# A change to a kernel

A Trainium2 kernel in Tile. Each change is traced through the code before it is run; then its result is given, and at the end why.

## The inputs

From the reference program:

~~~python
D_MODEL = 1024
BATCH = 1
SEQ = 256
DEPTH = 2
N_A_LAYERS = DEPTH // 2
N_B_LAYERS = DEPTH - N_A_LAYERS
MEM_TOKENS = 256
D_FF = 2816
HEAD_DIM = 64
MEM_HEADS = 4
MEM_WIDTH = MEM_HEADS * HEAD_DIM
MLSTM_HEADS = 4
MLSTM_HEAD_DIM = 192
MLSTM_WIDTH = MLSTM_HEADS * MLSTM_HEAD_DIM
MLSTM_CHUNK = 128
CONV_WIDTH = 4
DILATED_GROUPS = ((128, 1), (512, 4), (2048, 16))
HEADS_PER_GROUP = 4
N_DIL_HEADS = HEADS_PER_GROUP * len(DILATED_GROUPS)
DIL_WIDTH = N_DIL_HEADS * HEAD_DIM
A_IN_WIDTH = 4 * MLSTM_WIDTH + 2 * MLSTM_HEADS + MEM_WIDTH
B_IN_WIDTH = DIL_WIDTH + MEM_WIDTH
NUM_BUCKETS = 32
MAX_DISTANCE = 2048
RMS_EPS = 1e-6
NEG_INF = -1e30
ATTN_SCALE = HEAD_DIM ** -0.5
kernel_name = 'yoco_mlstm_dilated_macaron_hybrid'
_drawn_inputs = setup_inputs
def setup_inputs(seed: int = 0) -> dict:
    key = jax.random.key(seed)
    ks = iter(jax.random.split(key, 40))
    nrm = lambda shape, scale: jax.random.normal(next(ks), shape, jnp.float32) * scale
    gain = lambda shape: 1.0 + nrm(shape, 0.02)
    D, F = D_MODEL, D_FF
    return {
        'x': nrm((BATCH, SEQ, D), 1.0),
        'mem': nrm((BATCH, MEM_TOKENS, D), 1.0),
        'ffn1_norm': gain((DEPTH, D)),
        'ffn1_w_gate': nrm((DEPTH, D, F), D ** -0.5),
        'ffn1_w_up': nrm((DEPTH, D, F), D ** -0.5),
        'ffn1_w_down': nrm((DEPTH, F, D), F ** -0.5),
        'ffn2_norm': gain((DEPTH, D)),
        'ffn2_w_gate': nrm((DEPTH, D, F), D ** -0.5),
        'ffn2_w_up': nrm((DEPTH, D, F), D ** -0.5),
        'ffn2_w_down': nrm((DEPTH, F, D), F ** -0.5),
        'mix_norm': gain((DEPTH, D)),
        'mem_norm': gain((DEPTH, D)),
        'w_mem_kv': nrm((DEPTH, D, 2 * MEM_WIDTH), D ** -0.5),
        'mem_q_norm': gain((DEPTH, HEAD_DIM)),
        'mem_k_norm': gain((DEPTH, HEAD_DIM)),
        'a_w_in': nrm((N_A_LAYERS, D, A_IN_WIDTH), D ** -0.5),
        'a_conv': nrm((N_A_LAYERS, CONV_WIDTH, 2 * MLSTM_WIDTH), CONV_WIDTH ** -0.5),
        'a_gate_bias': jnp.concatenate([nrm((N_A_LAYERS, MLSTM_HEADS), 0.1),
                                        3.0 + nrm((N_A_LAYERS, MLSTM_HEADS), 0.5)], axis=-1),
        'a_h_norm': gain((N_A_LAYERS, MLSTM_HEADS, MLSTM_HEAD_DIM)),
        'a_w_out': nrm((N_A_LAYERS, MLSTM_WIDTH + MEM_WIDTH, D), (MLSTM_WIDTH + MEM_WIDTH) ** -0.5),
        'b_w_q': nrm((N_B_LAYERS, D, B_IN_WIDTH), D ** -0.5),
        'b_q_norm': gain((N_B_LAYERS, HEAD_DIM)),
        'b_w_out': nrm((N_B_LAYERS, DIL_WIDTH + MEM_WIDTH, D), (DIL_WIDTH + MEM_WIDTH) ** -0.5),
        'kv_norm': gain((D,)),
        'w_kv': nrm((D, 2 * DIL_WIDTH), D ** -0.5),
        'kv_k_norm': gain((HEAD_DIM,)),
        'rel_bias': nrm((NUM_BUCKETS, N_DIL_HEADS), 0.3),
    }
def setup_inputs(seed=0):
    import zlib
    import numpy as np
    out = dict(_drawn_inputs(seed))
    spreads = {}
    factors = {'ffn1_norm': 4.447,
     'ffn2_norm': 5.416,
     'mix_norm': 3.933,
     'mem_norm': 8.0,
     'mem_q_norm': 8.0,
     'mem_k_norm': 8.0,
     'a_h_norm': 6.461,
     'b_q_norm': 8.0,
     'kv_norm': 8.0,
     'kv_k_norm': 8.0,
     'rel_bias': 2.822}
    for name, (base, spread) in spreads.items():
        noise = np.random.default_rng([zlib.crc32(name.encode()), seed]).standard_normal(out[name].shape)
        drawn = base * np.exp(spread * noise) if base else spread * noise
        out[name] = __import__('jax').numpy.asarray(drawn.astype(out[name].dtype))
    for name, factor in factors.items():
        out[name] = (out[name] * factor).astype(out[name].dtype)
    return out
~~~

## The kernel

This version passes the check below. Parts that the changes do not touch are left out, as marked.

~~~python
from contextlib import ExitStack
import numpy as np
import concourse.bass as bass
import concourse.tile as tile
from concourse import mybir
F32 = mybir.dt.float32
F32R = mybir.dt.float32r
BF16 = mybir.dt.bfloat16
AF = mybir.ActivationFunctionType
ALU = mybir.AluOpType
AX = mybir.AxisListType
PSUM = bass.MemoryType.PSUM
DRAM = bass.MemoryType.DRAM
P = 128
D = 1024
NK = D // P
# ... lines 17 to 21 left out
DK = 192
MW = 768
# ... lines 24 to 33 left out
def turned(layer, which, b):
    return b < NB - 1 and ((layer, which) != (0, 1) or b > 1)
# ... lines 36 to 53 left out
PARTS = (("a", 0), ("b", 1), ("c", 3), ("d", 2))
# ... lines 55 to 57 left out
NEEDS = {1: "ab", 5: "c", 6: "", 2: "d", 7: "", 4: "", 3: ""}
FOLDED = {("kv",): 3, ("gu", 1, 1): 4, ("bq",): 5, ("mkv", 0): 7, ("mkv", 1): 8}
A_ORDER = (6, 7, 0, 1, 2, 3, 4, 5)
# ... lines 61 to 79 left out
def _stream():
    units = []
    def proj(key, name, index, cols, each):
        k = 0
        while k < NK:
            n = min(each, NK - k)
            width = n * sum(b - a for _, a, b in cols)
            units.append((key + (k,), (name, index, cols, k, n), width))
# ... lines 88 to 91 left out
    def single(key, name, index, lo, hi, kper):
        proj(key, None, index, ((name, lo, hi),), kper)
# ... lines 94 to 99 left out
    def ffn(layer, which):
        g, u, d = (f"ffn{which}_w_{s}" for s in ("gate", "up", "down"))
# ... lines 102 to 104 left out
        def dn(b):
            for c in range(2):
                rows = "turned" if turned(layer, which, b) else None
                units.append((("dn", layer, which, b, c), (d, layer, rows, 2 * b + c, 1), D))
        def st(b, m):
            for k in (0, 2):
                parts = tuple((layer, which, b, i, k) for n, i in PARTS if n in NEEDS[m])
                units.append((("st", layer, which, b, m, k), ("parts", layer, parts, k, 2), 1024))
        plan, left = _plan(layer, which)
        for step in plan:
            if step[0] == "memory":
                memory(MEMORY[layer, which, last])
            elif step[0] == "pre":
                c = next(order)
                units.append((("pre", c), ("b_w_out", 0, None, c, 1), D))
            else:
                last = step[1]
                {"gu": gu, "dn": dn, "st": st}[step[0]](*step[1:])
        gu(NB - 1)
        for b in left + [NB - 1]:
# ... lines 125 to 134 stand in the diff
        single(("kv", b), "w_kv", None, b * 512, (b + 1) * 512, 2)
    ffn(1, 1)
    for b in range(2):
        single(("bq", b), "b_q", None, b * 512, (b + 1) * 512, 2)
    rest = list(order)
    for c in B_ORDER:
        units.append((("bo", c), ("b_w_out", 0, None, c, 1) if c in rest else None, D))
    ffn(1, 2)
    return units
def _shared(units):
    parts = dict.fromkeys(p for _, src, _ in units if src and src[0] == "parts" for p in src[2])
    return [((layer, which, b, i, k),
             (None, layer, tuple((f"ffn{which}_w_{s}", (b + i % 2) * FB, (b + i % 2 + 1) * FB)
                                 for s in ("gate", "up")), k + i // 2 * 4, 2), 1024)
            for layer, which, b, i, k in parts]
def _pack(units, w):
    parts = []
    for _, src, _ in units + _shared(units):
        if src is None or src[0] == "parts":
            continue
        name, index, cols, k, n = src
        if cols is None or cols == "turned":
# ... lines 157 to 160 left out
            parts.append(a.reshape(-1))
            continue
        pieces = []
        for cname, lo, hi in cols:
            a = w[cname][index] if index is not None else w[cname]
            pieces.append(a[k * P:(k + n) * P, lo:hi].reshape(n, P, hi - lo))
        parts.append(np.concatenate(pieces, axis=2).transpose(1, 0, 2).reshape(-1))
    return np.concatenate(parts)
def _bucket(dist):
    max_exact = 16
    d_f = np.maximum(dist, 1).astype(np.float32)
    large = max_exact + (np.log(d_f / np.float32(max_exact)) / np.float32(np.log(2048 / max_exact))
                         * np.float32(16)).astype(np.int32)
    large = np.minimum(large, 31)
    return np.where(dist < max_exact, dist, large)
# ... lines 176 to 186 left out
    return np.concatenate([ident, tri, ones, hot, mask], axis=1)
# ... lines 188 to 192 left out
class _Model:
# ... lines 194 to 203 left out
        self.slots = {}
# ... lines 205 to 211 left out
        lo = ap.offset % a[0][0] if a[0][0] else ap.offset
# ... lines 213 to 219 left out
    def ready(self, ap, write=False, engine=None):
        name, lo, hi = self.span(ap)
        base, marks = self.marks.get(name, (0.0, ()))
# ... lines 223 to 225 left out
    def lag(self, before, engine, written=True):
# ... lines 227 to 229 left out
    def mark(self, ap, t, write, engine):
        name, lo, hi = self.span(ap)
        if name not in self.marks:
            return
        base, marks = self.marks[name]
        marks = [m for m in marks if not (lo <= m[0] and m[1] <= hi and m[2] <= t and write >= m[3])]
        self.marks[name] = (base, marks + [(lo, hi, t, write, engine)])
    def tile(self, key, bufs, t, bank=False):
        held = self.slots.setdefault(key, [])
        base = 0.0
        if len(held) >= bufs:
            old = held.pop(0)
            b, marks = self.marks.pop(old, (0.0, ()))
            base = max([b] + [m[2] + 0.2 for m in marks])
        held.append(t.tensor.name)
        if bank:
            self.banks.add(t.tensor.name)
        self.marks[t.tensor.name] = (base, [])
    def free(self, key, bufs):
        held = self.slots.get(key, [])
# ... lines 250 to 253 left out
    def product(self, columns, cycles, rows, outs, ins):
        window = 10.24 / 3
        at = max([self.ready(a, False, "tensor") for a in ins] +
# ... lines 257 to 264 left out
    def run(self, engine, cost, outs, ins, delay=0.0):
        at = max([self.ready(a, False, engine) for a in ins] +
# ... lines 267 to 325 left out
        self.model, self.pool, self.bufs = model, pool, bufs
        self.bank = space == PSUM
    def tile(self, shape, dtype, tag=None, bufs=None, name=None):
        kw = {k: v for k, v in (("tag", tag), ("bufs", bufs)) if v is not None}
        t = self.pool.tile(shape, dtype, name=name, **kw)
        self.model.tile((id(self), tag or name), bufs or self.bufs, t[:], self.bank)
        return t
# ... lines 333 to 336 left out
FREE = "free"
class _Chain:
    def __init__(self, steps, ready):
        self.steps, self.ready = steps, ready
        self.done, self.busy, self.free = False, False, False
class _Kernel:
# ... lines 343 to 349 left out
        self.offset = []
        off = 0
        for _, src, width in stored:
            self.offset.append(off)
            off += P * width if src and src[0] != "parts" else 0
        self.tiles = {}
# ... lines 356 to 360 left out
        self.raw = {}
        self.stored, self.slots, self.made, self.partp = {}, {}, {}, None
# ... lines 363 to 367 left out
        def pool(name, bufs=1, **kw):
# ... lines 369 to 376 left out
        self.work = pool("work", 2)
        self.mm = pool("mm", 2, space=PSUM)
        self.tp = pool("tp", 2, space=PSUM)
        self.acc = pool("acc", 4, space=PSUM)
        self.dram = pool("dram", space=DRAM)
        self.banks = {"tp": self.tp, "acc": self.acc}
        self.held = {"tp": 0, "acc": 0}
    def pool(self, ctx, name, bufs=1, **kw):
# ... lines 385 to 389 left out
    def spawn(self, steps):
        c = _Chain(steps, self.now)
        self.side.append(c)
        return c
# ... lines 394 to 423 left out
    def finish(self, *chains):
        for c in chains:
            while c is not None and not c.done:
                e = self.earliest() if not self.nested else c
                self.step(c if c.ready <= e.ready else e)
    def wait(self, *chains):
        for c in chains:
            while not c.done:
                self.model.latest = max(self.model.latest, c.ready + 0.01)
                yield
# ... lines 434 to 463 left out
        tiles = []
        for _ in range(n):
            tiles.append((yield from self.psum("acc", shape, name, True)))
# ... lines 467 to 470 left out
    def leaving(self, chain):
        def steps():
            yield from self.wait(chain)
            self.leave("tp")
        self.spawn(steps())
    def load_unit(self):
        i, self.loaded = self.loaded, self.loaded + 1
        src, width = self.units[i][1:]
        if src is None or src[0] == "parts":
            return
        raw = self.rawp.tile([P, 1024], F32, tag="raw", name=f"raw{i}")
# ... lines 482 to 485 left out
        self.raw[i] = raw
    def begin_parts(self, layer, which, plan, pool):
        self.partp, self.slots = pool, {}
# ... lines 489 to 493 left out
    def part_ready(self):
# ... lines 495 to 501 left out
        chains = [self.made.get(c) for c in self.before_part()]
        if not all(c is not None and c.done for c in chains):
            return False
        first = next(m for m in NEEDS if n in NEEDS[m])
        return self.index[("st",) + self.pairs[p] + (first, k)] <= self.next + SOON or \
            self.model.clock["sync"] < self.now + LEAD
    def next_part(self):
        p, n, i, k = self.todo.pop(0)
        pair = self.pairs[p]
        pool, tag = (self.work, "mem") if n == "a" and pair[:2] != (0, 1) else (self.partp, f"p{n}{k}")
        t = pool.tile([P, 1024], F32, tag=tag, name=f"p{n}{k}")
        self.slots[pair, n, k] = t
# ... lines 514 to 517 left out
    def remade(self, pair, m, k):
        a, b, c, d = (self.slots.get((pair, n, k)) for n in "abcd")
        if m in (2, 6):
            yield from self.wait(self.made[pair, 5, k])
# ... lines 522 to 526 left out
    def parts(self, i):
        n = self.units[i][2]
        return [slice(0, n // 2), slice(n // 2, n)] if i < 2 else [slice(0, n)]
    def emit_unit(self):
        i, self.next = self.next, self.next + 1
        key, src, width = self.units[i]
        hi = self.ring.tile([P, 1024], F32R, tag="hi", name=f"hi{i}")
        lo = self.ring.tile([P, 1024], F32R, tag="lo", name=f"lo{i}")
# ... lines 535 to 539 left out
        def steps(raw):
# ... lines 541 to 546 left out
            if src[0] == "parts" and SLOTS[key[4]][1]:
                yield from self.wait(self.made[key[1:4], SLOTS[key[4]][1], key[5]])
# ... lines 549 to 554 left out
            else:
                chunks = [(slice(j * each, (j + 1) * each), self.gains[gain][:, k + j:k + j + 1])
# ... lines 557 to 592 left out
        self.tiles[i] = (hi, lo, c)
# ... lines 594 to 614 left out
        key = self.units[i][0]
        raw = self.slots.get((key[1:4], SLOTS[key[4]][0], key[5])) if key[0] == "st" else self.raw.get(i)
# ... lines 617 to 625 left out
        at = max(model.ready(raw[:, :self.units[i][2]]),
                 model.free((id(self.ring), "hi"), RING), model.free((id(self.ring), "lo"), RING))
# ... lines 628 to 635 left out
        hi, lo, chain = self.tiles[i]
# ... lines 637 to 651 left out
    def transpose(self, out, in_, ident):
        self.pe.transpose(out, in_, ident)
        self.model.product(2 * P, 2 * P, P, [out], [in_])
    def mm3(self, ps, x, w, start, stop, more=False):
# ... lines 656 to 683 left out
    def transposed(self, src, hi, lo, chunks, gain=None):
        nc = self.nc
        ps = yield from self.psum("tp", [P, 4, P], "tps")
# ... lines 687 to 705 left out
        lo = self.keep.tile([P, NK, P], F32R, tag=f"xl{t}", name=f"xl{t}")
        return hi, lo
    def norm(self, t, h, gain, later):
        if h == 0:
            self.xT[t] = self.xt_tiles(t)
        else:
            yield from self.wait(self.normed[t][0])
# ... lines 713 to 722 left out
                self.rstd[t] = self.tiny.tile([P, 1], F32, tag=f"rstd{t}", bufs=2, name="rstd")
# ... lines 724 to 762 left out
    def freed_bank(self, *chains):
        for c in chains:
            while not c.free:
                e = self.earliest()
                self.step(c if c.ready <= e.ready else e)
# ... lines 768 to 780 left out
    def block(self, x, key, n, kper, after):
        b = self.bank
        self.bank = 1 - b
        ps = self.bank_of(b, str(key[0]))
        self.project(ps[:, :n], x, key, n, kper)
        self.holder[b] = self.spawn(after(ps))
        self.tick()
        return self.holder[b]
# ... lines 789 to 833 left out
    def ffn(self, layer, which, after, memory=None):
        with ExitStack() as ctx:
            self.ffn_in(layer, which, after, memory, self.pool(ctx, f"ffn{layer}{which}"))
    def ffn_in(self, layer, which, after, memory, fp):
        nc = self.nc
        acc, chains, hT, blocks, made = [], {}, {}, {}, {}
# ... lines 840 to 850 left out
        def activated(ps, t, out, last=False):
            yield from self.wait(self.stats[t])
            rstd = self.rstd[t]
            sil = self.work.tile([P, FB], F32, tag="ta", bufs=4, name="sil")
# ... lines 855 to 860 left out
        def hidden(b, t):
            def steps(ps):
                h = self.work.tile([P, FB], F32, tag="ta", bufs=4, name="h")
                yield from activated(ps, t, h, (b, t) == (NB - 1, 1))
                tp = yield from self.psum("tp", [P, 512], "tph")
                for c in range(2):
                    self.transpose(tp[:, c * P:(c + 1) * P], h[:, c * P:(c + 1) * P], self.ident)
                yield
                yield from room(b, t)
                hh, hl = (fp.tile([P, 512], F32R, tag=tag, bufs=4, name=tag)[:, :FB] for tag in ("hh", "hl"))
                yield from self.split(hh, hl, tp[:, :FB])
                self.leave("tp")
                hT[b, t] = [tuple(a[:, c * P:(c + 1) * P] for a in (hh, hl)) for c in range(2)]
            return steps
        def hidden_blocks(b, t):
            def steps(ps):
                h = self.work.tile([P, FB], F32, tag="ta", bufs=4, name="h")
                yield from activated(ps, t, h)
                if b not in blocks:
                    yield from self.vacant(fp, "hb", HB)
                    yield from held_by(turning, HB)
                if b not in blocks:
                    blocks[b] = fp.tile([P, 4, 2, 2, 32], F32, tag="hb", bufs=HB, name="hb")
                nc.vector.transpose(blocks[b][:, :, :, t, :].rearrange("p j c t -> p c j t"),
                                    h.rearrange("p (c j e) -> p c j e", c=2, j=4))
            return steps
        def placed(b, before):
            yield from self.wait(*before)
# ... lines 889 to 911 left out
        def steps(b):
            return hidden_blocks if turned(layer, which, b) else hidden
        def gu(b, t):
            follow(b, t, self.block(t, ("gu", layer, which, b), 512, 2, steps(b)(b, t)))
        def add(t, f, a):
            nc.vector.scalar_tensor_tensor(self.x[t][:, f], a, 0.5, self.x[t][:, f],
                                           ALU.mult, ALU.add)
        def dn(b, t):
            if len(acc) == t:
                self.freed_bank(*[made[t, i] for i in range(2)])
                acc.append([self.acc.tile([P, 512], F32, tag="acc", name=f"acc{t}{h}")
                            for h in range(2)])
            self.finish(chains.pop((b, t)))
            parts = hT.pop((b, t))
# ... lines 926 to 928 left out
            groups = [(slice(h * 512, (h + 1) * 512), acc[t][h], b == 0, last) for h in range(2)]
# ... lines 930 to 951 left out
        def sums():
            yield from self.wait(*self.normed[0], *self.normed[1])
# ... lines 954 to 967 left out
            part = [xs[i // 2][:, i % 2 * 4:i % 2 * 4 + 4, :] for i in range(4)]
# ... lines 969 to 982 left out
        def seventh(b, m):
            self.finish(chains["sums"])
            s, bank = seven.setdefault(b, {}), None
            first = m in (1, 5, 6)
            if m == 6:
                self.held["tp"] += 1
                s[m] = None, self.tp.tile([P, 512], F32, tag="tp", name="gups")
# ... lines 990 to 1010 left out
            def total(before, out, a, c, tag=None):
                def steps():
                    yield from self.wait(*[s[n] for n in before])
                    if tag:
                        s[out] = self.work.tile([P, 512], F32, tag=tag, name=out)
                    nc.vector.tensor_tensor(s[out], a, s[c], ALU.add)
# ... lines 1017 to 1022 left out
            def halved(before, a, *which):
                def steps():
                    if before:
                        yield from self.wait(s[before])
                        yield FREE
                    yield from hidden_blocks(*which)(s[a] if before else ps)
# ... lines 1029 to 1064 left out
                ps = [self.acc.tile([P, 512], F32, tag="acc", name="gups") for _ in range(2)]
# ... lines 1066 to 1069 left out
                ps = [self.acc.tile([P, 512], F32, tag="acc", name="gups") for _ in range(2)]
# ... lines 1071 to 1091 left out
    def memory_kv(self, layer, pool):
# ... lines 1093 to 1096 left out
        chains = []
        def keys(m):
            def steps(ps):
                kn = self.work.tile([P, 512], F32, tag="kn", name="kn")
                yield from self.wait(self.mem_stats[m])
                rstd = self.mem_rstd[m]
                nc.scalar.activation(vm[:, m, :], ps[:, 256:], AF.Copy, scale=rstd)
                yield from self.head_norm(ps[:, :256], 4, kn[:, :256], rstd)
                tp = yield from self.psum("tp", [P, 4, P], "tpk")
                for c in range(2):
                    self.transpose(tp[:, c, :], kn[:, c * P:(c + 1) * P], self.ident)
                yield
                nc.scalar.activation(kmT[:, :, m * P:(m + 1) * P], tp[:, :2, :], AF.Copy, scale=mk)
                self.leave("tp")
            return steps
        ps = []
# ... lines 1113 to 1133 left out
    def memory_attn(self, qT, rq, scaled, layer, dst):
        nc = self.nc
        kmT, vm, chains = self.mem
        yield from self.wait(*chains)
        yield from self.when(kmT, vm, *qT)
        turned = []
# ... lines 1140 to 1145 left out
        yield from self.wait(*scaled)
        for j, ps in enumerate(scores):
# ... lines 1148 to 1155 left out
            for c in range(2):
                nc.scalar.activation(p[:, c, :], ps[:, c, :], AF.Exp, bias=nm[:, c:c + 1],
                                     scale=rq[:, j, c:c + 1], accum_out=den[:, c:c + 1])
# ... lines 1159 to 1183 left out
    def out_part(self, key, t, acc, haT, order, chunks, after=None, halves=False):
        nc = self.nc
        last = chunks[-1] == order[-1]
        pairs = [(c, h) for c in chunks for h in range(2)]
        if halves:
            pairs.sort(key=lambda i: i[1])
        if last:
            pairs = pairs[:-2 * TAIL] + [(c, h) for h in range(2) for c in chunks[-TAIL:]]
        for c, h in pairs:
            wh, wl = self.get(key, c)
            self.until(max(self.model.ready(a) for a in (wl, haT[c][1])))
            f = slice(h * 512, (h + 1) * 512)
            self.mm3(acc[h], haT[c], (wh[:, f], wl[:, f]),
                     c == order[0], c == order[-1])
            if c == order[-1]:
                nc.vector.tensor_tensor(self.x[t][:, f], acc[h], self.x[t][:, f], ALU.add)
            if h == 1:
                self.release(key, c)
            self.tick()
        if last:
            for h in range(2):
                after(t, h)
    def mixer_a(self, after):
        nc, io = self.nc, self.io
        with ExitStack() as ctx:
            mp = self.pool(ctx, "ma")
            convw = self.tiny.tile([P, 12, 4], F32, name="convw")
# ... lines 1211 to 1218 left out
            vx = mp.tile([P, 13 * P], F32, name="vx")
            vx = vx[:, :8 * (DK + 1)].rearrange("p (t h e) -> p t h e", t=2, h=4)
            nc.gpsimd.memset(vx[:, :, :, DK:DK + 1], 1.0)
            qT = [mp.tile([P, 3, 256], F32, name=f"qT{i}") for i in range(2)]
            kT = [mp.tile([P, 3, 256], F32, name=f"kT{i}") for i in range(2)]
# ... lines 1224 to 1236 left out
            ha = [mp.tile([P, MW], F32, name=f"ha{t}") for t in range(2)]
            def query(t):
                def steps(ps):
                    yield from self.wait(self.stats[t])
                    rstd = self.rstd[t]
                    nc.vector.scalar_tensor_tensor(g[:, t, :], ps[:, 256:264], rstd, gbias,
                                                   ALU.mult, ALU.add)
                    qn = self.work.tile([P, 512], F32, tag="kn", name="qn")
                    yield from self.query_rms(ps[:, :256], 4, qn[:, :256], rq[t], rstd, scaled[t])
                    tp = yield from self.psum("tp", [P, 4, P], "tpq")
                    for c in range(2):
                        self.transpose(tp[:, c, :], qn[:, c * P:(c + 1) * P], self.ident)
                    yield
                    nc.scalar.activation(qmT[t], tp[:, :2, :], AF.Copy, scale=mq)
                    self.leave("tp")
                return steps
            def gates():
                f = g[:, :, 4:8]
                nc.vector.scalar_tensor_tensor(ab, f, -1.0, f, ALU.mult, ALU.max)
                nc.vector.tensor_scalar(nlf, f, -1.0, 0.0, ALU.mult, ALU.max)
                yield
                nc.scalar.activation(ab, ab, AF.Exp, scale=-1.0)
                nc.scalar.activation(ab, ab, AF.Ln, bias=1.0)
                yield
                nc.vector.tensor_tensor(nlf, nlf, ab, ALU.add)
                yield
                pu = yield from self.psum("acc", [P, 512], "pu")
# ... lines 1264 to 1269 left out
                self.leave("acc")
                nc.vector.tensor_tensor_scan(ncg, uT, uT, 0.0, ALU.max, ALU.max)
                nc.vector.tensor_scalar(ncg, ncg, -1.0, None, ALU.mult)
# ... lines 1273 to 1281 left out
                nc.vector.tensor_copy(uc, tpu[:, :16].rearrange("p (t c) -> p t c", t=2))
                self.leave("tp")
                nc.vector.tensor_tensor(em, uc[:, :, 0:4], g[:, :, 0:4], ALU.subtract)
                nc.vector.tensor_tensor(em, em, uc[:, :, 4:8], ALU.add)
                yield
                nc.scalar.activation(em, em, AF.Exp)
                yield from self.when(hgain)
                nc.vector.tensor_scalar(hgain, hgain, 0.5, None, ALU.mult)
# ... lines 1290 to 1304 stand in the diff
                    for j in range(1, 4):
                        nc.vector.scalar_tensor_tensor(y[:, c, j:], tp[:, :256 - j], w[:, 3 - j:4 - j],
# ... lines 1307 to 1341 stand in the diff
                for h in (2 * pair, 2 * pair + 1):
                    e = mp.tile([P, 384], F32, tag="hh", bufs=4, name="e")
                    nc.vector.tensor_scalar(e[:, 0:256], ncb[:, h, :], uc[:, 0, h:h + 1], 0.0,
                                            ALU.add, ALU.min)
                    nc.vector.tensor_scalar(e[:, 256:384], ncb[:, h, P:256], uc[:, 1, h:h + 1], 0.0,
                                            ALU.add, ALU.min)
                    es.append(e)
                yield
                for e in es:
                    nc.scalar.activation(e, e, AF.Exp)
                    for s in (slice(0, P), slice(256, 384)):
                        nc.gpsimd.affine_select(e[:, s], e[:, s], pattern=[[1, P]],
                                                compare_op=ALU.is_ge, fill=0.0, base=0,
                                                channel_multiplier=-1)
                yield
                yield from self.wait(*wait)
                yield from self.when(kT[pair], qT[pair], *es)
                banks = yield from self.psums(2, [P, 512], "sc")
                for n in range(2):
                    for cols, s, t in ((slice(0, 256), slice(0, P), slice(0, 256)),
                                       (slice(256, 384), slice(P, 256), slice(P, 256))):
                        for j, ps in enumerate(banks):
                            c, r = (2 * j, slice(0, P)) if n == 0 else \
                                   (1, slice(64 * j, 64 * j + 64))
                            self.matmul(ps[:, cols], kT[pair][r, c, s], qT[pair][r, c, t],
                                        n == 0 and t.start == 0, n == 1, True)
                yield
                for ps, e in zip(banks, es):
                    w = mp.tile([P, 384], F32, tag="hl", bufs=4, name="w")
# ... lines 1371 to 1378 stand in the diff
                pn3 = pn[:, :2 * (DK + 1)].rearrange("p (t e) -> p t e", t=2)
                self.matmul(pn3[:, 0, :], w[:, 0:P], vx[:, 0, h, :], True, True)
                self.matmul(pn3[:, 1, :], w[:, P:256], vx[:, 0, h, :], True, False)
                self.matmul(pn3[:, 1, :], w[:, 256:384], vx[:, 1, h, :], False, True)
                yield
                den = self.small.tile([P, 2], F32, tag="dn", name="dn")
                nd = self.small.tile([P, 2], F32, tag="dn2", name="nd")
                nc.vector.tensor_copy(den, pn3[:, :, DK])
                nc.vector.scalar_tensor_tensor(nd, den, -1.0, den, ALU.mult, ALU.max)
                nc.vector.tensor_tensor(nd, nd, em[:, :, h], ALU.max)
                nc.vector.reciprocal(nd, nd)
                hm = mp.tile([P, 2, DK], F32, tag="hh", bufs=4, name="hm")
# ... lines 1391 to 1397 stand in the diff
                    nc.scalar.activation(junk[:, :DK], hm[:, t, :], AF.Square,
                                         accum_out=ss[:, t:t + 1])
                r = self.rpow(ss, 2, 1.0 / DK)
                yield
                f = slice(h * DK, (h + 1) * DK)
# ... lines 1403 to 1424 stand in the diff
                    yield from self.when(*[ha[t][:, c * P:(c + 1) * P] for c in chunks])
                    yield from self.transposed(ha[t], *haTt[t], chunks)
                    yield
            query_chains, memory_chains, half = [], [], []
            def remember(t):
                yield from self.wait(*memory_chains[:t])
                yield from self.memory_attn([qmT[t][:, c, :] for c in range(2)],
                                            rq[t].rearrange("p (c j) -> p j c", j=2), scaled[t], 0,
                                            lambda: haM[t])
            def first_block(t):
# ... lines 1435 to 1469 stand in the diff
    def shared_in(self, kp):
        nc, io = self.nc, self.io
        kT = kp.tile([P, 6, 256], F32, name="kTs")
        v = kp.tile([P, 2, MW], F32, name="vs")
        rel = self.tiny.tile([32, 12], F32, name="rel")
        kg = self.kg
        def biases():
            nc.sync.dma_start(rel, io["rel_bias"])
            hot = self.work.tile([32, 384], F32, tag="ta", bufs=4, name="hot")
            nc.sync.dma_start(hot, io["consts"][0:32, 384:768])
            mask = self.work.tile([12, 384], F32, tag="ta", bufs=4, name="mask")
# ... lines 1481 to 1484 left out
            rr = self.work.tile([12, 384], F32, tag="ta", bufs=4, name="rr")
            nc.vector.tensor_tensor(rr, pb[0:12, :384], mask, ALU.add)
# ... lines 1487 to 1489 left out
        def taken(b, t):
            nk = (8, 4, 0)[b]
            def steps(ps):
                yield from self.wait(self.stats[t])
                rstd = self.rstd[t]
                if nk < 8:
                    v0 = (0, 0, 256)[b]
                    nc.scalar.activation(v[:, t, v0:v0 + 512 - nk * 64], ps[:, nk * 64:],
                                         AF.Copy, scale=rstd)
                if nk:
                    kn = self.work.tile([P, 512], F32, tag="kn", name="kn")
                    yield from self.head_norm(ps[:, :nk * 64], nk, kn[:, :nk * 64], rstd)
                    tp = yield from self.psum("tp", [P, 4, P], "tpk")
                    for c in range(nk // 2):
                        self.transpose(tp[:, c, :], kn[:, c * P:(c + 1) * P], self.ident)
                    nc.scalar.activation(kT[:, 4 * b:4 * b + nk // 2, t * P:(t + 1) * P],
                                         tp[:, :nk // 2, :], AF.Copy, scale=kg)
                    self.leave("tp")
            return steps
        def kept(name, a, chains):
            yield from self.wait(*chains)
            self.kept[name] = self.dram.tile([P, a.free_size()], F32, name=f"kept{name}")
            nc.sync.dma_start(self.kept[name], a)
        self.spawn(biases())
        self.kept, chains = {}, []
# ... lines 1515 to 1521 left out
    def mixer_b(self, after):
        nc, io = self.nc, self.io
        with ExitStack() as ctx:
            mp = self.pool(ctx, "mb")
            self.kT = mp.tile([P, 6, 256], F32, name="kTs")
# ... lines 1527 to 1534 left out
            qT = [mp.tile([P, NK, P], F32, name=f"qTb{t}") for t in range(2)]
            rq = [self.tiny.tile([P, 16], F32, name=f"rqb{t}") for t in range(2)]
            haT, scaled = [None, None], [[], []]
            def query(b, t):
                def steps(ps):
                    qn = self.work.tile([P, 512], F32, tag="kn", name="qn")
                    yield from self.wait(self.stats[t])
                    rstd = self.rstd[t]
                    yield from self.query_rms(ps, 8, qn, rq[t][:, 8 * b:8 * b + 8], rstd, scaled[t])
                    tp = yield from self.psum("tp", [P, 4, P], "tpq")
                    for c in range(4):
                        self.transpose(tp[:, c, :], qn[:, c * P:(c + 1) * P], self.ident)
                    nc.scalar.activation(qT[t][:, 4 * b:4 * b + 3, :], tp[:, 0:3, :], AF.Copy, scale=qg)
                    nc.scalar.activation(qT[t][:, 4 * b + 3, :], tp[:, 3, :], AF.Copy, scale=mq)
                    self.leave("tp")
                return steps
            def score(t, p, queries, before, out):
                yield from self.wait(*queries, *before)
# ... lines 1553 to 1558 left out
                    tiles = [self.work.tile([P, 3, P], F32, tag="ta", bufs=4, name="s")
                             for _ in lanes]
# ... lines 1561 to 1572 left out
                yield from self.wait(scaled[t][p])
# ... lines 1574 to 1584 left out
            def attend(t, j, scored, tiles, pT):
                yield from self.wait(scored)
# ... lines 1587 to 1607 left out
            def values(t, p, lanes, pT, before):
                yield from self.wait(*lanes, *before)
# ... lines 1610 to 1624 left out
            def remember(t, queries, before):
                yield from self.wait(*queries, *before)
# ... lines 1627 to 1630 left out
            def attention(t):
                queries = []
                for p in range(2):
                    queries.append(self.block(t, ("bq", p), 512, 2, query(p, t)))
                    pT, tiles = [[], []], []
                    before = lanes[0][2 * p:2 * p + 2] + pairs[0][p:p + 1] if t else []
                    before += lanes[t][:2] if t and p else []
                    scored = self.spawn(score(t, p, queries[p:], before, tiles))
# ... lines 1639 to 1643 left out
            def out(t, pool, tag):
                chunks = [tuple(a[:, c, :] for a in haT[t]) for c in range(NK)]
                acc = [pool.tile([P, 512], F32, tag=tag, name=f"oacc{t}{h}") for h in range(2)]
# ... lines 1647 to 1657 left out
    def run(self, stop=None):
        nc, io = self.nc, self.io
        self.x, self.xT = [], [None, None]
        self.rstd, self.stats, self.normed = [None, None], [None, None], [[], []]
# ... lines 1662 to 1667 left out
        ps = self.tp.tile([P, 512], F32, tag="tp", name="warm")
# ... lines 1669 to 1672 left out
        heads = [g[:, 72 + i:73 + i] for i in range(6)]
# ... lines 1674 to 1677 left out
        def load_x(t):
            self.x.append(self.keep.tile([P, D], F32, name=f"x{t}"))
            nc.sync.dma_start(self.x[t], io["x"][0, t * P:(t + 1) * P, :])
            self.rstd[t] = self.tiny.tile([P, 1], F32, tag=f"rstd{t}", bufs=2, name="rstd")
# ... lines 1682 to 1694 left out
        def store(t, h):
            f = h if isinstance(h, slice) else slice(h * 512, (h + 1) * 512)
# ... lines 1697 to 1716 left out
                return
            self.mixer_b(store if stop == 5 else then(6))
        if stop == 5:
            return
        self.ffn(1, 2, store)
_PLAIN = ["x", "mem", "a_gate_bias", "a_h_norm", "rel_bias"]
def _arrays(inputs):
    w = {k: np.asarray(v) for k, v in inputs.items()}
# ... lines 1725 to 1730 stand in the diff
    arrays["conv"] = np.ascontiguousarray(w["a_conv"][0].T.reshape(12, P, 4).transpose(1, 0, 2))
    heads = [w["mem_k_norm"][0], w["mem_k_norm"][1], w["mem_q_norm"][0], w["mem_q_norm"][1],
             w["kv_k_norm"], w["b_q_norm"][0]]
    norms = [w["ffn1_norm"][0], w["mix_norm"][0], w["ffn2_norm"][0], w["kv_norm"],
             w["ffn1_norm"][1], w["mix_norm"][1], w["ffn2_norm"][1], w["mem_norm"][0],
             w["mem_norm"][1]]
    arrays["gains"] = np.concatenate([a.reshape(NK, P).T for a in norms] +
                                     [np.concatenate([a, a])[:, None] for a in heads], axis=1)
    arrays["consts"] = _consts()
    arrays["xT"] = np.ascontiguousarray(w["x"][0].T.reshape(4, 2, P, 2 * P).transpose(0, 2, 1, 3))
    w["memT"] = np.ascontiguousarray(w["mem"][0].T.reshape(2, 4, P, 2 * P).transpose(0, 2, 1, 3)).reshape(2 * P, D)
# ... lines 1742 to 1747 left out
def kernel(**inputs):
# ... lines 1749 to 1753 left out
    io = {k: nc.dram_tensor(f"in_{k}", a.shape, mybir.dt.from_np(a.dtype), kind="ExternalInput").ap()
          for k, a in arrays.items()}
    out = nc.dram_tensor("out_0", (1, 256, D), F32, kind="ExternalOutput").ap()
# ... lines 1757 to 1760 left out
~~~

## The check

Each version is built for the chip and then run in the instruction-level simulator with its race detector on. The run must end, and the outputs must be finite and agree with the reference within bounds. A version can fail by a data race, a semaphore race, a deadlock, NaN or inf, wrong values, a read of memory that it has not written, or a refusal by the build. The simulator fills memory that was never written with NaN and refuses most reads of bytes that still belong to an earlier tile. Tile gives a tile its slot at its first write; tiles of one tag take their slots in the order in which the code first writes them, while other ready work may be reordered; a deadlock over slots is found when the kernel is built.

## Change 1, to the kernel above

~~~diff
--- before.py
+++ after.py
@@ -125,10 +125,8 @@
             dn(b)
     ffn(0, 1)
     single(("a", "gq"), "a_gq", None, 0, 264, 3)
-    for key, lo in (("q0", 0), ("k0", MW), ("v0", 2 * MW),
-                    ("q1", 384), ("k1", MW + 384), ("v1", 2 * MW + 384),
-                    ("o0", 3 * MW), ("o1", 3 * MW + 384)):
-        single(("a", key), "a_w_in", 0, lo, lo + 384, 2)
+    for b in range(6):
+        single(("a", b), "a_in", None, b * 512, (b + 1) * 512, 2)
     rows(("ao",), "a_w_out", 0, A_ORDER)
     ffn(0, 2)
     for b in range(3):
@@ -1290,15 +1288,15 @@
                 for t in range(2):
                     half.append(self.small.tile([P, 1], F32, tag=f"half{t}", bufs=1, name="half"))
                     nc.vector.tensor_scalar(half[t], self.rstd[t], 0.5, None, ALU.mult)
-            def conv(pre, base, dst):
+            def conv(pre, chunks):
                 yield from self.when(*pre)
-                y = mp.tile([P, 3, 256], F32, tag="y", bufs=2, name="y")
-                for c in range(3):
+                y = mp.tile([P, 4, 256], F32, tag="y", bufs=2, name="y")
+                for c, (at, i, dst) in enumerate(chunks):
                     tp = yield from self.psum("tp", [P, 512], "tpc")
                     for t in range(2):
-                        self.transpose(tp[:, t * P:(t + 1) * P], pre[t][:, c * P:(c + 1) * P],
+                        self.transpose(tp[:, t * P:(t + 1) * P], pre[t][:, at * P:(at + 1) * P],
                                        self.ident)
-                    w = convw[:, base + c, :]
+                    w = convw[:, i, :]
                     yield
                     nc.scalar.activation(y[:, c, :], tp[:, :256], AF.Copy, scale=w[:, 3:4])
                     yield
@@ -1307,35 +1305,37 @@
                                                        y[:, c, j:], ALU.mult, ALU.add)
                     self.leave("tp")
                     yield
-                    nc.scalar.activation(dst[:, c, :], y[:, c, :], AF.Tanh, scale=0.5)
+                    nc.scalar.activation(dst, y[:, c, :], AF.Tanh, scale=0.5)
                     yield
-                    nc.vector.scalar_tensor_tensor(dst[:, c, :], dst[:, c, :], 1.0, y[:, c, :],
-                                                   ALU.add, ALU.mult)
-            def qk(name, base, dst, between=lambda t: None):
+                    nc.vector.scalar_tensor_tensor(dst, dst, 1.0, y[:, c, :], ALU.add, ALU.mult)
+            def part(i):
+                kind, i = divmod(i, 6)
+                return (qT, kT)[kind][i // 3][:, i % 3, :]
+            def qk(b, groups, between=lambda t: None):
                 pre = []
                 def copy(t):
                     def steps(ps):
-                        pr = self.work.tile([P, 384], F32, tag="ta", bufs=4, name="pre")
-                        nc.scalar.activation(pr, ps[:, :384], AF.Copy, scale=self.rstd[t])
+                        pr = mp.tile([P, 512], F32, tag="pre", bufs=4, name="pre")
+                        nc.scalar.activation(pr, ps, AF.Copy, scale=self.rstd[t])
                         pre.append(pr)
                         yield
                     return steps
                 for t in range(2):
                     between(t)
-                    c = self.block(t, ("a", name), 384, 2, copy(t))
+                    c = self.block(t, ("a", b), 512, 2, copy(t))
                 self.finish(c)
-                return self.spawn(conv(pre, base, dst))
-            def vproj(pair):
-                def copy(t):
-                    def steps(ps):
-                        nc.scalar.activation(vx[:, t, 2 * pair:2 * pair + 2, 0:DK],
-                                             ps[:, :384].rearrange("p (h e) -> p h e", h=2),
-                                             AF.Copy, scale=self.rstd[t])
-                        yield
-                    return steps
-                for t in range(2):
-                    c = self.block(t, ("a", f"v{pair}"), 384, 2, copy(t))
-                self.finish(c)
+                at, chains = 0, []
+                for g in groups:
+                    chains.append(self.spawn(conv(pre, [(at + n, i, part(i)) for n, i in enumerate(g)])))
+                    at += len(g)
+                return chains
+            def value(t):
+                def steps(ps):
+                    nc.scalar.activation(vx[:, t, 0:2, 0:DK], ps[:, :384].rearrange("p (h e) -> p h e", h=2),
+                                         AF.Copy, scale=self.rstd[t])
+                    nc.scalar.activation(vx[:, t, 2, 0:P], ps[:, 384:], AF.Copy, scale=self.rstd[t])
+                    yield
+                return steps
             def scores(pair, wait, ws):
                 yield from self.when(uc, ncb)
                 es = []
@@ -1371,8 +1371,11 @@
                     nc.vector.scalar_tensor_tensor(w, ps[:, :384], DK ** -0.5 / 4, e, ALU.mult, ALU.mult)
                     self.leave("acc")
                     ws.append(w)
-            def head(h, scored, ws):
+            def head(h, scored, ws, before):
                 yield from self.wait(scored)
+                while len(before) < 2:
+                    yield 0.05
+                yield from self.wait(*before)
                 w = ws[h % 2]
                 yield from self.when(w)
                 pn = yield from self.psum("acc", [P, 512], "pn")
@@ -1391,7 +1394,7 @@
                 nc.vector.tensor_tensor(hm, pn3[:, :, :DK],
                                         nd.unsqueeze(2).to_broadcast([P, 2, DK]), ALU.mult)
                 self.leave("acc")
-                yield
+                yield FREE
                 ss = self.small.tile([P, 2], F32, tag="ss", name="ssh")
                 for t in range(2):
                     junk = self.work.tile([P, 512], BF16, tag="junk", bufs=1, name="junk")
@@ -1403,22 +1406,33 @@
                 for t in range(2):
                     nc.vector.scalar_tensor_tensor(ha[t][:, f], hm[:, t, :], r[:, t:t + 1],
                                                    hgain[:, f], ALU.mult, ALU.mult)
-            def heads(pair, wait):
+            def heads(pair, wait, before):
                 ws = []
                 scored = self.spawn(scores(pair, wait, ws))
-                return [self.spawn(head(2 * pair + j, scored, ws)) for j in range(2)]
-            def oproj(pair, wait, ts):
-                def gated(t):
-                    def steps(ps):
-                        sg = self.work.tile([P, 384], F32, tag="ta", bufs=4, name="sg")
-                        nc.scalar.activation(sg, ps[:, :384], AF.Tanh, scale=half[t])
-                        yield from self.wait(*wait)
-                        f = slice(pair * 384, (pair + 1) * 384)
-                        nc.vector.scalar_tensor_tensor(ha[t][:, f], sg, 1.0, ha[t][:, f],
-                                                       ALU.add, ALU.mult)
-                        yield
-                    return steps
-                return [self.block(t, ("a", f"o{pair}"), 384, 2, gated(t)) for t in ts]
+                return [self.spawn(head(2 * pair + j, scored, ws, before)) for j in range(2)]
+            def gate(t, ps, parts):
+                n = ps.free_size()
+                sg = mp.tile([P, 512], F32, tag="pre", bufs=4, name="sg")[:, :n]
+                nc.scalar.activation(sg, ps, AF.Tanh, scale=half[t])
+                yield FREE
+                lo = 0
+                for f, wait in parts:
+                    yield from self.wait(*wait)
+                    width = f.stop - f.start
+                    nc.vector.scalar_tensor_tensor(ha[t][:, f], sg[:, lo:lo + width], 1.0, ha[t][:, f],
+                                                   ALU.add, ALU.mult)
+                    lo += width
+                    yield
+            def value_gate(t):
+                def steps(ps):
+                    nc.scalar.activation(vx[:, t, 2, P:DK], ps[:, :64], AF.Copy, scale=self.rstd[t])
+                    nc.scalar.activation(vx[:, t, 3, 0:DK], ps[:, 64:256], AF.Copy, scale=self.rstd[t])
+                    yield from gate(t, ps[:, 256:], [(slice(0, 256), chains)])
+                return steps
+            def last_gate(t):
+                def steps(ps):
+                    yield from gate(t, ps, [(slice(256, 384), chains), (slice(384, MW), chains1)])
+                return steps
             def turned(t, parts):
                 for chunks, waits in parts:
                     yield from self.wait(*waits)
@@ -1435,35 +1449,39 @@
                 query_chains.append(self.block(t, ("a", "gq"), 264, 3, query(t)))
                 if t == 1:
                     query_chains.append(self.spawn(gates()))
-            waits = [qk("q0", 0, qT[0], first_block), qk("k0", 6, kT[0])]
-            vproj(0)
-            self.finish(*query_chains)
-            chains = heads(0, waits)
+            waits = qk(0, [(0, 1, 2, 6)], first_block)
+            early, late = qk(1, [(7, 8), (3, 4)])
+            values = [self.block(t, ("a", 2), 512, 2, value(t)) for t in range(2)]
+            self.finish(*values, *query_chains)
+            chains = heads(0, [*waits, early], values)
             for t in range(2):
                 memory_chains.append(self.spawn(remember(t)))
-            waits = [qk("q1", 3, qT[1]), qk("k1", 9, kT[1])]
-            vproj(1)
-            self.finish(*chains)
-            chains1 = heads(1, waits)
+            waits = [late, *qk(3, [(5, 9, 10, 11)])]
+            gated0 = []
+            for t in range(2):
+                gated0.append(self.block(t, ("a", 4), 512, 2, value_gate(t)))
+                if t == 0:
+                    self.finish(*chains)
+                    chains1 = heads(1, waits, gated0)
             haT, haTt = [None, None], [None, None]
-            gated0 = oproj(0, chains, [0, 1])
             first, rest = [], []
             for t in range(2):
-                gated1 = oproj(1, chains1, [t])[0]
+                gated1 = self.block(t, ("a", 5), 512, 2, last_gate(t))
                 tiles = self.xt_tiles(t)
                 haT[t] = [tuple(a[:, c, :] for a in tiles) for c in range(6)] + \
                          [tuple(a[:, c, :] for a in haM[t]) for c in range(2)]
                 haTt[t] = tiles
-                first.append(self.spawn(turned(t, [([0, 1, 2], [gated0[t]])])))
-                rest.append(self.spawn(turned(t, [([3, 4, 5], [first[t], gated1])])))
+                first.append(self.spawn(turned(t, [([0, 1], [gated0[t]])])))
+                rest.append(self.spawn(turned(t, [([2, 3, 4, 5], [first[t], gated1])])))
+            self.freed_bank(*chains1)
             acc = [[self.acc.tile([P, 512], F32, tag="acc", name=f"oacc{t}{h}") for h in range(2)]
                    for t in range(2)]
             for t in range(2):
                 self.finish(memory_chains[t], first[t])
-                self.out_part("ao", t, acc[t], haT[t], A_ORDER, A_ORDER[:5])
+                self.out_part("ao", t, acc[t], haT[t], A_ORDER, A_ORDER[:4])
             for t in range(2):
                 self.finish(rest[t])
-                self.out_part("ao", t, acc[t], haT[t], A_ORDER, A_ORDER[5:], after)
+                self.out_part("ao", t, acc[t], haT[t], A_ORDER, A_ORDER[4:], after)
     def shared_kv(self):
         with ExitStack() as ctx:
             self.shared_in(self.pool(ctx, "kv"))
@@ -1725,6 +1743,9 @@
     units = _stream()
     a = w["a_w_in"][0]
     w["a_gq"] = np.concatenate([a[:, 4 * MW + 8:], a[:, 4 * MW:4 * MW + 8]], axis=1)
+    q, k, v, o = (a[:, i * MW:(i + 1) * MW] for i in range(4))
+    w["a_in"] = np.concatenate([q[:, :384], k[:, :384], q[:, 384:640], v[:, :512], q[:, 640:], k[:, 384:],
+                                v[:, 512:], o], axis=1)
     w["b_q"] = w["b_w_q"][0].reshape(D, 4, 2, P).transpose(0, 2, 1, 3).reshape(D, D)
     arrays = {k: np.ascontiguousarray(w[k]) for k in _PLAIN}
     arrays["a_h_norm"] = arrays["a_h_norm"].reshape(1, MW)
~~~

### Trace

1. The hunks in order.
- `_stream`: six 512-wide units `("a", 0..5)` from `a_in` replace eight 384-wide ones.
- `conv`: takes `(at, i, dst)` chunks; `y` becomes [P,4,256], tag "y", bufs 2.
- `part`, `qk`, `value`: `pre` moves to `mp`, tag "pre", bufs 4, [P,512]; one `conv` chain per group; `value` writes part of `vx`.
- `head`: new `before` wait; `yield FREE` after `leave("acc")`.
- `gate`, `value_gate`, `last_gate`: `sg` shares tag "pre"; `value_gate` completes `vx`.
- Driver: new block order, `freed_bank(*chains1)`, `A_ORDER` split at 4.
- `_arrays`: builds `a_in`.

2. Columns of `a_in`. The widths 384+384+256+512+128+384+256+768 sum to 3072 = 6×512.
- Block 0: q[0:384], k[0:128], chunks 0,1,2,6.
- Block 1: k[128:384], q[384:640], chunks 7,8,3,4.
- Block 2: v[0:512].
- Block 3: q[640:768], k[384:768], chunks 5,9,10,11.
- Block 4: v[512:768], o[0:256].
- Block 5: o[256:768].

The `qk` groups name exactly these chunks. `part(6)` is `kT[0][:,0,:]`, `part(3)` is `qT[1][:,0,:]`, `part(11)` is `kT[1][:,2,:]`. `convw[:, i, :]` equals the old `base + c`. In `qk(1)`, `at` runs 0,1 and then 2,3. A unit is 2×512 = 1024 wide, the width of the `raw`, `hi` and `lo` tiles.

3. Writes of `vx`. `value` writes heads 0 and 1 from `ps[:, :384]` and head 2 [0:128] from v[384:512]. `value_gate` writes head 2 [128:192] from v[512:576] and head 3 from v[576:768]. Column 192 comes from the memset. Every element gets a writer; those of columns 0:192 are ScalarE reads of fp32 PSUM into SBUF.

Is `vx` read before it is written? Heads 0 and 1 take `values`, finished before the spawn. Heads 2 and 3 spin on `while len(before) < 2` and then `self.wait(*before)` on `gated0`. `value_gate(1)` writes `vx[:, 1, 2:4]` at its first step, before its chain can be done. So the matmul on `vx[:, 1, h, :]` is traced after its writer. The handling of a yielded `0.05` in `step` is left out.

4. Gate columns. `value_gate` gates `ha[:, 0:256]` with `sg[:, 0:256]` after `chains` (heads 0, 1 write 0:384). `last_gate` gates 256:384 with `sg[:, 0:128]` = o[256:384] after `chains`, then 384:768 with `sg[:, 128:512]` = o[384:768] after `chains1`. Each column is gated once. `first` transposes chunks 0,1 (columns 0:256) after `gated0[t]`; `rest` takes 2..5 after `gated1`. `A_ORDER[:4]` = (6,7,0,1) and `[4:]` = (2,3,4,5) agree. `start` still falls on chunk 6 and `stop` on chunk 5. `ps.free_size()` gives 256 and 512.

5. Closure names. `value_gate(0)` reads `chains`, assigned earlier. `chains1` is assigned in the t = 0 trip, before any `last_gate` exists. The waits among chains run `chains` → `gated0` → `chains1` → `gated1` → `rest`, with no back edge. The `yield FREE` in `gate` comes after the Tanh, the last read of `ps`, and before the wait on `chains1`.

6. Tag "pre", four slots, first writes in code order.
- Tiles 1,2: block 0. Tiles 3,4: block 1.
- Tiles 5,6: block 3, needing two of 1–4 released.
- Tiles 7,8: `sg` of block 4. Tiles 9,10: `sg` of block 5.

Can a write wait on a reader that depends on it? Tiles 1,2 are read by the transposes of conv A, and 3,4 by `early` and `late`; none needs tiles 5 onward. Tiles 5,6 are read by conv D. Tiles 7,8 are read by the gate multiplies after heads 0,1. Tiles 9,10 are read after heads 2,3, which need conv D and `late`. With 9 and 10 held, tiles 1–8 have all been given slots, so nothing upstream of heads 2,3 still wants one. Without reordering, the question is whether `late` is traced after the copy into tile 5. That copy needs one slot, and tiles 1,2 free without `late`. No cycle forms.

7. Tag "y", two slots, four convs: A, `early`, `late`, D. Before, each `qk` spawned one conv; now `early` and `late` spawn together, with A possibly unfinished. `late`'s first write `activation(y[:, 0, :], tp...)` can need A's slot while holding a "tp" slot.

Is there a cycle? Suppose the code order is `early` c0, `late` c0, then A's remaining chunks. The tp tiles get slots in write order. `late`'s tp stays held until A's `y` is released. That needs A's later tp tiles, which pass through the other slot. That slot's holders are `early` (it has its `y`), A itself, the query transposes and `gates`. A second stuck holder could be `late` c1's tp, whose readers could run only after `late`'s `y` has a slot. If `late` c0 and c1 both precede A's last chunk in code order, both slots stick.

A is spawned a whole `qk(1)` earlier: two projections of 8 k-chunks × three matmuls × 512 columns, with ticks stepping it. For `late` to fill both slots, it would need to run a full chunk ahead of A's fourth chunk. A chunk's steps are alike in every conv, and A had two blocks of lead. The stepping rule is left out. The deadlock is possible in form but not shown by the printed lines.

8. Tag "acc", four slots. The old code had no `freed_bank(*chains1)`. Now the four `oacc` tiles are made after heads 2,3 pass `leave("acc")` and `yield FREE`, so both `pn` tiles and the score banks come earlier in code order. `freed_bank` steps the earliest chain, so `gated0[1]`, `late` and D advance. The `memory_attn` PSUM lines are left out; `finish(memory_chains[t], first[t])` still precedes the first write of `acc[t]`, and `remember` was spawned before block 3. With t = 0 writing two tiles, `memory_chains[1]` may be open, but two slots remain free then.

9. Tags "hh" and "hl". `finish(*chains)` still precedes `heads(1, ...)`. "hh" sees e0,e1,hm0,hm1, then e2,e3,hm2,hm3; each new tile's predecessor four back has all readers traced. "hl" holds four `w`.

10. SBUF. `mp` grows by 4×2048 = 8192 bytes for "pre" and 2×1024 = 2048 for `y`, 10240 bytes per partition. Tag "ta" in `work` loses its [P,384] users; visible others include [P,3,P] and [12,384] at 1536 bytes, so it does not shrink. The other pool sizes are left out and the total cannot be formed. During `mixer_a` no ffn pool is open, since `ffn` closes its own.

11. Weighing. Indices, `vx` coverage and gating agree with the packing. No fault is certain from the printed lines. The possible ones rank as follows: the unformed SBUF total after 10 KiB of growth, then the "y"/"tp" slot cycle of step 7. The riskiest new access is the read of `vx[:, 1, 2:4, :]` by heads 2,3, closed by `while len(before) < 2` and `yield from self.wait(*before)`. The version is forecast to pass.

Verdict before the run: it passes the check (chance of passing: 66 in 100).

### Result

The version deadlocked.

~~~text
DeadlockException: Deadlock detected!
Tile y_2312 (needed by I-2334, InstActivation from kernel.py::288) is waiting for a slot of tag 'y' (without tag= or offset=, a tile's tag is its name) of pool 'ma' (bufs=2); all of that tag's slots are held by y_2193, y_2311.
Tile raw109_2396 (needed by I-2397, InstDMACopy from kernel.py::288) is waiting for a slot of tag 'raw' of pool 'raw' (bufs=6); all of that tag's slots are held by raw103_2236, raw104_2272, raw105_2279, raw106_2336, raw107_2342, raw108_2351.
Tile tpc_2402 (needed by I-2403, InstMatmult from kernel.py::651) is waiting for a slot of tag 'tp' of pool 'tp' (bufs=2); all of that tag's slots are held by tpc_2321, tpc_2381.
If the tiles on a line above must be live at the same time, raise bufs= for their tag or give some of them another tag.
  line 1778, in kernel: with tile.TileContext(nc, ) as tc:
~~~

## Trying a fix

Step 7 of the trace found this fault: y_2312, likely the `y` of `late`, needs a slot held by y_2193 and y_2311, while tpc_2321 and tpc_2381 hold the "tp" slots tpc_2402 needs. A repair must free `y` without a further "tp" tile: one `y` per chunk.

~~~diff
--- before.py
+++ after.py
@@ -1291,6 +1291,5 @@
             def conv(pre, chunks):
                 yield from self.when(*pre)
-                y = mp.tile([P, 4, 256], F32, tag="y", bufs=2, name="y")
-                for c, (at, i, dst) in enumerate(chunks):
+                for at, i, dst in chunks:
                     tp = yield from self.psum("tp", [P, 512], "tpc")
                     for t in range(2):
@@ -1299,14 +1298,15 @@
                     w = convw[:, i, :]
                     yield
-                    nc.scalar.activation(y[:, c, :], tp[:, :256], AF.Copy, scale=w[:, 3:4])
+                    y = mp.tile([P, 256], F32, tag="y", bufs=6, name="y")
+                    nc.scalar.activation(y, tp[:, :256], AF.Copy, scale=w[:, 3:4])
                     yield
                     for j in range(1, 4):
-                        nc.vector.scalar_tensor_tensor(y[:, c, j:], tp[:, :256 - j], w[:, 3 - j:4 - j],
-                                                       y[:, c, j:], ALU.mult, ALU.add)
+                        nc.vector.scalar_tensor_tensor(y[:, j:], tp[:, :256 - j], w[:, 3 - j:4 - j],
+                                                       y[:, j:], ALU.mult, ALU.add)
                     self.leave("tp")
                     yield
-                    nc.scalar.activation(dst, y[:, c, :], AF.Tanh, scale=0.5)
+                    nc.scalar.activation(dst, y, AF.Tanh, scale=0.5)
                     yield
-                    nc.vector.scalar_tensor_tensor(dst, dst, 1.0, y[:, c, :], ALU.add, ALU.mult)
+                    nc.vector.scalar_tensor_tensor(dst, dst, 1.0, y, ALU.add, ALU.mult)
             def part(i):
                 kind, i = divmod(i, 6)
~~~

Once a chunk's `y` is written, its remaining work needs no new "tp" or "y" slot, and the four chains work on one `y` each at a time with six slots, so the cycle through `y` cannot form. Six slots of 1024 bytes take 6144 bytes per partition, 2048 less than in the failing version. The raw line should clear as a consequence. What remains open is a second slot cycle through "pre", "acc" or left-out lines, which the deadlock may have hidden. Chance of passing: 77 in 100.

The patched version passed the check.

The pass confirms that one `y` per chunk in six slots removes the deadlock; the patched version was not run on a chip. The patch cures the fault, adds no wait and keeps the change, giving up two of eight chunk buffers. "A repair must free `y` without a further "tp" tile" is too strong: `bufs=4` on the old tile would give each of the four chains a slot, likely clearing the cycle for 8192 more bytes per partition.

## Why change 1 failed

A slot is released once its holder's accesses are all done. The deciding rule is that chains which each keep a tile's slot while taking further tiles can deadlock when more of them are live at once than the tag has `bufs`. Here `y = mp.tile([P, 4, 256], F32, tag="y", bufs=2, name="y")` lived for a whole chain, and each chunk took a new `tpc`. The message names the tags and the tiles but no chain: which chains hold `tpc_2321` and `tpc_2381` is not shown, and the rule by which the chains are stepped is left out.

The passing kernel had the same form, likely protected by distance, since no wait is printed: one chain per `qk`, three chunks, the third chain six blocks after the first instead of two.

On a chip. The build stops while the instructions are being ordered, so no program exists and nothing reaches a chip.

The trace in hindsight. Step 7 drew the cycle, then discounted it: "A had two blocks of lead". It assumed those blocks let A reach its fourth chunk. The printed code has no such wait: the only wait in `qk` is `self.finish(c)`, on the copy, and `conv` takes `y` without the `vacant` guard that `hidden_blocks` uses. A grew to four chunks and shared two "tp" slots with the `query` and `gates` chains, while `late` needs only its two chunks to fill both slots.

Its condition was also incomplete: `early` finishing would free a slot, so both holders must still be unfinished.

Step 6's "tiles 1,2 free without `late`" is false, since A's remaining transposes can wait on "tp" slots that `late` holds. Step 11 ranked SBUF above this cycle; the 10240 bytes recount correctly, the message reports no lack of space, and the patched version keeps the 8192 bytes of "pre".

To carry over. When a change spawns more chains at once than a tag has `bufs`, and each chain keeps that tile while taking further slots of a second tag, look for a printed wait that bounds the live chains. A head start in code order is not such a wait.
